# A change to a kernel

A Trainium2 kernel in raw Bass. Each change is traced through the code before it is run; then its result is given, and at the end why.

## The inputs

From the reference program:

~~~python
D_MODEL = 1024
BATCH = 1
SEQ = 256
DEPTH = 1
GRID_W = 64
CTX_LEN = 256
CONV_W = 3
M_HEADS = 4
M_HEAD_DIM = 128
M_WIDTH = M_HEADS * M_HEAD_DIM
M_CHUNK = 64
A_HEADS = 4
A_SUB_DIM = 64
A_V_DIM = 2 * A_SUB_DIM
A_WIDTH = A_HEADS * A_V_DIM
Q_BLOCK = 128
ROPE_BASE = 10000.0
ROPE_FREQS = A_SUB_DIM // 4
S_HEADS = 8
S_HEAD_DIM = 64
S_WIDTH = S_HEADS * S_HEAD_DIM
S_GROUPS = 2
S_STATE = 128
S_CHUNK = 64
S_CONV_DIM = S_WIDTH + 2 * S_GROUPS * S_STATE
D_FF = 2816
N_BRANCH = 3
N_MOD = 6
IN_SPLITS = (2 * M_WIDTH, M_WIDTH, M_WIDTH, 4 * M_HEADS, A_WIDTH, A_WIDTH, A_WIDTH, S_WIDTH, S_CONV_DIM, 2 * S_HEADS, N_BRANCH * D_MODEL)
D_IN = sum(IN_SPLITS)
NORM_EPS = 1e-6
DEPTH_2 = 2
EPS = 1e-6
DN_QK_HEADS = 8
DN_V_HEADS = 16
DN_HEAD_DIM = 128
DN_REP = DN_V_HEADS // DN_QK_HEADS
DN_KEY_W = DN_QK_HEADS * DN_HEAD_DIM
DN_VAL_W = DN_V_HEADS * DN_HEAD_DIM
DN_CONV_W = 2 * DN_KEY_W + DN_VAL_W
DN_IN_W = DN_CONV_W + DN_VAL_W + 4 * DN_V_HEADS
DN_CONV = 5
DN_CHUNK = 64
def setup_inputs(seed=0):
    out = dict(first_inputs(seed))
    for name, value in second_inputs(seed + 1).items():
        if name != "x":
            out[name + "_2"] = value
    return out
def setup_inputs(seed=0):
    import zlib
    import numpy as np
    out = dict(_drawn_inputs(seed))
    spreads = {}
    factors = {'norm1_g': 3.078,
     'norm2_g': 2.901,
     'm_conv_b': 8.0,
     'm_igate_b': 50.567,
     'm_norm_g': 7.459,
     'a_qnorm_g': 8.0,
     'a_knorm_g': 8.0,
     'a_lambda': 5.462,
     'a_subln_g': 5.267,
     's_conv_b': 7.396,
     's_d': 51.117,
     's_norm_g': 4.965,
     'norm1_g_2': 6.471,
     'norm2_g_2': 33.559,
     'final_g_2': 7.35,
     'dn_norm_g_2': 8.0,
     'att_qn_g_2': 8.0,
     'att_kn_g_2': 8.0}
    for name, (base, spread) in spreads.items():
        noise = np.random.default_rng([zlib.crc32(name.encode()), seed]).standard_normal(out[name].shape)
        drawn = base * np.exp(spread * noise) if base else spread * noise
        out[name] = jnp.asarray(drawn.astype(out[name].dtype))
    for name, factor in factors.items():
        out[name] = (out[name] * factor).astype(out[name].dtype)
    return out
~~~

## The kernel

This version passes the check below. Parts that the changes do not touch are left out, as marked.

~~~python
import itertools
import math
from contextlib import ExitStack
import numpy as np
import concourse.bass as bass
from concourse import mybir
F32 = mybir.dt.float32
U32 = mybir.dt.uint32
ALU = mybir.AluOpType
ACT = mybir.ActivationFunctionType
AX = mybir.AxisListType.X
D = 1024
# ... lines 13 to 42 left out
class Steps:
    def __init__(self, sems, name, by=1):
        self.sems, self.name, self.by = sems, name, by
# ... lines 46 to 49 left out
    def sem(self, key):
        return self.sems(self.name + "_" + stage(key))
    def up(self, *key):
# ... lines 53 to 60 left out
        return self.sem(key[0]), self.by
# ... lines 62 to 64 left out
    def of(self, *key):
        if self.counting:
            return None, 0
        at = self.table[key]
        return at if isinstance(at, tuple) else (self.sem(key[0]), at)
class Engine:
    def __init__(self, e, steps):
        self.e, self.steps, self.known = e, steps, {}
    def wait_ge(self, sem, n):
        if n > self.known.get(id(sem), 0):
            self.known[id(sem)] = n
            self.e.wait_ge(sem, n)
    def __call__(self):
        if self.steps.last:
            self.wait_ge(*self.steps.last)
        return self.e
# ... lines 81 to 89 left out
        self.aps, self.table = aps, {}
# ... lines 91 to 103 left out
class Ring:
    def __init__(self, aps, sems):
        self.aps, self.sems, self.end = aps, sems, {}
        self.reset()
    def reset(self):
        self.used, self.loaded = 0, 0
        self.count = [0] * len(self.aps)
        self.seen = [0] * len(self.aps)
    def use(self, p, kt, w):
        i = self.used % len(self.aps)
        self.seen[i] += 16
        p.wait_ge(self.sems[i], self.seen[i])
        self.used += 1
        return self.aps[i][:, 0:kt * w].rearrange("p (k n) -> p k n", k=kt)
    def done(self, *free, back=1):
        self.end[self.used - back] = free
    def lend(self):
        self.used += 1
        return self.used - 1
    def load(self, s, src, kt, w):
        i = self.loaded % len(self.aps)
        for f in self.end.get(self.loaded - len(self.aps), ()):
            s.wait_ge(*f)
        self.count[i] += 16
        self.loaded += 1
        s.e.dma_start(self.aps[i][:, 0:kt * w], src).then_inc(self.sems[i], 16)
    def skip(self):
        self.loaded += 1
# ... lines 132 to 158 left out
def weave_lag(gens, each=None, lag=1):
    live, gens, n = [], list(gens), 0
    while gens or live:
        if gens and n % lag == 0:
            live.append(gens.pop(0))
        n += 1
        for g in list(live):
            try:
                next(g)
            except StopIteration:
                live.remove(g)
        if each:
            each()
# ... lines 172 to 181 left out
def run(gen):
    for _ in gen:
        pass
class Kernel:
    def __init__(self, nc, I, out, stop=99):
        self.nc, self.I, self.out, self.stop = nc, I, out, stop
        self.ctx = ExitStack()
        made = {}
        def sems(name):
            if name not in made:
                made[name] = self.ctx.enter_context(nc.semaphore(name))
            return made[name]
        self.P, self.V, self.A, self.G = (Steps(sems, n) for n in ("pe", "dve", "act", "pool"))
        self.D = Steps(sems, "dma", 16)
# ... lines 196 to 200 left out
        slots = [self.alloc(4096) for _ in range(4)]
        self.rings = [Ring(slots[0:3], [sems(f"early{i}") for i in range(3)]),
                      Ring(slots, [sems(f"ring{i}") for i in range(4)])]
        self.rows_ring = Ring([slots[3][:, 0:2048], slots[3][:, 2048:4096]], [sems(f"wrow{i}") for i in range(2)])
        self.ring = self.rings[0]
        self.sems = sems
        self.memory()
    def alloc(self, n):
# ... lines 209 to 217 left out
    def row(self, name):
        o, l = RO[name]
        return self.rows[:, o:o + l]
    def memory(self):
        self.cols, self.rows = self.alloc(NCOL), self.alloc(NROW)
# ... lines 223 to 238 left out
    def all_done(self, e, stage):
        for S in (self.P, self.V, self.A, self.G):
            if S is not e.steps and (stage + ".end",) in S.table:
                e.wait_ge(*S.of(stage + ".end"))
    def sp_setup(self, s):
        I, D = self.I, self.D
        s.e.dma_start(self.cols, I["cols"]).then_inc(*D.up("cols.in", 0))
        s.e.dma_start(self.rows, I["rows"].to_broadcast([128, NROW])).then_inc(*D.up("rows.in", 0))
        s.e.dma_start(self.x[:, 0:2, :], I["ctx"][0].rearrange("(t p) n -> p t n", p=128)).then_inc(*D.up("ctx.in", 0))
        s.e.dma_start(self.x[:, 2:4, :], I["x"][0].rearrange("(t p) n -> p t n", p=128)).then_inc(*D.up("x.in", 0))
    def pool_setup(self, g):
        g.wait_ge(*self.D.of("cols.in", 0))
        g.wait_ge(*self.D.of("rows.in", 0))
# ... lines 252 to 258 left out
    def ready(self, e):
        e.wait_ge(*self.D.of("cols.in", 0))
        e.wait_ge(*self.D.of("rows.in", 0))
# ... lines 262 to 267 left out
    def pe_mod(self, p):
        def second(n):
            p.wait_ge(*self.A.of("mod.row", n))
# ... lines 271 to 274 left out
            t.then_inc(*self.P.up("mod.tr", n))
            self.banks.give(("mod.tr", n), self.V.of("mod.M", n))
        p.wait_ge(*self.A.of("set.cs", 0))
        for n in range(4):
            ch = self.ring.use(p, 8, 512)
            b = self.banks.take(p, "mod.mm", n)
            mm(p, b[0:2, :], [(self.cs[:, k, 0:2], ch[:, k, :]) for k in range(8)]).then_inc(*self.P.up("mod.mm", n))
# ... lines 282 to 287 left out
    def act_mod(self, a):
        for n in range(4):
            a.wait_ge(*self.P.of("mod.mm", n))
            if n > 1:
                a.wait_ge(*self.P.of("mod.tr", n - 2))
            act(a, self.mrow[n % 2][0:2, :], self.banks.at("mod.mm", n)[0:2, :], ACT.Copy
                ).then_inc(*self.A.up("mod.row", n))
    def dve_mod(self, v):
        for n in range(4):
            v.wait_ge(*self.P.of("mod.tr", n))
            v().tensor_tensor(self.M[0][:, 4 * n:4 * n + 4, :],
                              self.banks.at("mod.tr", n)[:, 0:8].rearrange("p (a b) -> p a b", b=2),
# ... lines 300 to 307 stand in the diff
        for r in range(lo, hi):
            s.e.dma_start(self.crow[r], self.I["crow"][r:r + 1, :].to_broadcast([128, 1024])
                          ).then_inc(*self.D.up("crow.in", r))
    def act_crow(self, a, lo, hi):
        for r in range(lo, hi):
            a.wait_ge(*self.D.of("crow.in", hi - 1))
            act(a, self.crow[r], self.crow[r], ACT.Silu).then_inc(*self.A.up("crow.silu", r))
    def dve_dots(self, v):
        V = self.V
        for n, (m, j0, conds) in enumerate(self.DOTS):
            w = self.rows_ring.use(v, 2, 1024)
            for j in range(2):
                for c, r in conds:
                    v.wait_ge(*self.A.of("crow.silu", r))
                    last = j == 1 and (c, r) == conds[-1]
                    v().tensor_tensor_reduce(self.spare, w[:, j, :], self.crow[r], 1.0, 0.0, ALU.mult, ALU.add,
                                             self.M[m][:, j0 + j, c:c + 1]
                                             ).then_inc(*(V.up("mod.dot", n) if last else V.up("mod.d")))
                    if last:
                        self.rows_ring.done(V.of("mod.dot", n))
                    if last and j0 == 46:
                        self.dve_bias(v, m)
                    yield
    def dve_bias(self, v, m):
        M, b = self.M[m], self.col(("b_mod", "ada_b0", "ada_b1")[m])
        for c, (lo, hi) in enumerate((((16, 48), (0, 0)), ((0, 48), (0, 48)), ((0, 48), (0, 16)))[m]):
            if hi:
                v().tensor_tensor(M[:, lo:hi, c], M[:, lo:hi, c], b[:, lo:hi], ALU.add).then_inc(*self.V.up("mod.b"))
# ... lines 336 to 350 left out
    def dve_norm(self, v, key, m, x, tiles, gname, M, shift, scale, hT):
        V, ab, nc = self.V, m["ab"], 2 if 0 in tiles else 1
# ... lines 353 to 357 left out
        for k in range(8):
            v.wait_ge(*self.P.of(key + ".tr", k))
            b = self.banks.at(key + ".tr", k)
            for lo, c in ((0, 1), (2, 0)):
                if lo in tiles:
# ... lines 363 to 365 left out
                    t.then_inc(*(V.up(key + ".hT", k) if lo == 2 or 2 not in tiles else V.up(key + ".hTc")))
# ... lines 367 to 415 left out
        for half in range(2):
# ... lines 417 to 422 left out
        for half in range(2):
# ... lines 424 to 435 left out
    def dve_transposes(self, v, key, dst, n, every=False):
# ... lines 437 to 457 left out
        V = self.V
# ... lines 459 to 469 left out
        V = self.V
# ... lines 471 to 501 left out
        P, V, A = self.P, self.V, self.A
# ... lines 503 to 524 left out
        P, V, A = self.P, self.V, self.A
# ... lines 526 to 562 left out
    def act_mgates(self, a, m):
        for d in range(2):
# ... lines 565 to 568 left out
            Fr = m["rows"][d]["Fr"]
# ... lines 570 to 573 left out
    def sp_mproj(self, s, rows):
        W = self.I["w_in"]
        self.ring.load(s, self.I["w_gate"], 8, 32)
        for c in range(4):
            self.ring.load(s, W[c], 8, 512)
            if c == 1:
# ... lines 580 to 595 stand in the diff
        ch = self.ring.use(p, 8, 32)
        b = self.banks.take(p, "mg.G")
        mm(p, b[0:32, :], [(ch[:, k, :], hT[:, k, :]) for k in range(8)]).then_inc(*P.up("mg.G", 0))
        self.ring.done(P.of("mg.G", 0))
        self.banks.give(("mg.G",), V.of("mg.G", 0))
        side = self.pe_mgates(p, m)
        for c, s in ((0, LAT), (1, ALL)):
            ch = self.ring.use(p, 8, 512)
            for _ in self.pe_channels(p, "ml.p", ch, hT, range(4), s, lambda j: V.of("ml.conv", j), 4 * c):
                next(side, None)
            self.ring.done(P.of("ml.p", 4 * c + 3))
        for name, tiles in (("v", (0, 1, 2, 3)), ("o", (2, 3))):
            ch = self.ring.use(p, 8, 512)
# ... lines 609 to 613 left out
        P, V, A = self.P, self.V, self.A
# ... lines 615 to 626 left out
        for _ in range(6):
# ... lines 628 to 632 left out
        P, V, A = self.P, self.V, self.A
# ... lines 634 to 646 left out
    def pe_mhead(self, p, m, n):
        P, V, A, w = self.P, self.V, self.A, n % 3
        i, h = divmod(n, 4)
        p.wait_ge(*A.of("ml.qk", 7))
        b = self.banks.take(p, "mh.qk", n)
        p.e.matmul(b, m["qT"][:, h, 128 * i:128 * i + 128], m["kT"][:, h, :], start=True, stop=True
                   ).then_inc(*P.up("mh.qk", n))
        self.banks.give(("mh.qk", n), V.of("mh.w1", n))
        for d in range(2):
            p.wait_ge(*V.of("mg.col", d))
            b = self.banks.take(p, "mh.a", n, d)
            p.e.matmul(b, self.ident[0:4, h:h + 1].to_broadcast([4, 128]), m["rows"][d]["ar"], start=True, stop=True
                       ).then_inc(*P.up("mh.a", n, d))
            self.banks.give(("mh.a", n, d), V.of("mh.d", n, d))
        yield
        yield
        p.wait_ge(*V.of("mh.w", n))
        b = self.banks.take(p, "mh.tr", n)
        for j in range(4):
            t = p.e.transpose(b[:, H4[j]], m["E"][w][0][:, H4[j]], self.ident)
        t.then_inc(*P.up("mh.tr", n))
        self.banks.give(("mh.tr", n), A.of("mh.wT", n))
        yield
        p.wait_ge(*A.of("mh.wT", n))
        p.wait_ge(*A.of("ml.v", 3))
        b = self.banks.take(p, "mh.y", n)
        mm(p, b[:, 0:128], [(m["PT"][w][:, j, :], m["v"][:, j, H4[h]]) for j in range(4)]).then_inc(*P.up("mh.y", n))
        self.banks.give(("mh.y", n), V.of("mh.y", n))
    def dve_mhead(self, v, m, n):
        P, V, A, G, w = self.P, self.V, self.A, self.G, n % 3
# ... lines 677 to 701 left out
    def act_mhead(self, a, m, n):
        w = n % 3
        for d in range(2):
            E = m["E"][w][d]
            a.wait_ge(*self.V.of("mh.d", n, d))
            act(a, E, E, ACT.Exp).then_inc(*self.A.up("mh.e", n, d))
        yield
        yield
        a.wait_ge(*self.P.of("mh.tr", n))
        if n > 2:
            a.wait_ge(*self.P.of("mh.y", n - 3))
        act(a, m["PT"][w], heads(self.banks.at("mh.tr", n), 4), ACT.Copy).then_inc(*self.A.up("mh.wT", n))
        yield
# ... lines 715 to 729 left out
        V, P = self.V, self.P
# ... lines 731 to 773 left out
        P, V, A = self.P, self.V, self.A
# ... lines 775 to 798 left out
    def dve_sgates(self, v, m):
        P, V, A = self.P, self.V, self.A
        s1, s2 = m["s1"], m["s2"]
        for d in range(2):
# ... lines 803 to 824 left out
            for n in range(2):
                seq, run = self.seen_from(d, n), None
                for j in reversed(seq):
                    if run is None:
# ... lines 829 to 831 left out
                        run = e["run"][n]
                        t = v().tensor_copy(run, tot[:, j:j + 1])
                    else:
                        ts(v, w[:, H4[j]], c[:, H4[j]], run, None, ALU.add, None).then_inc(*V.up("sg.wc"))
                        t = v().tensor_tensor(run, run, tot[:, j:j + 1], ALU.add)
                    t.then_inc(*(V.up("sg.run", d, n) if j == seq[0] else V.up("sg.runj")))
# ... lines 838 to 848 left out
    def act_sgates(self, a, m):
        A, V = self.A, self.V
        for d in range(2):
# ... lines 852 to 858 left out
            for n in range(2):
                a.wait_ge(*V.of("sg.run", d, n))
# ... lines 861 to 865 left out
                yield
# ... lines 867 to 876 stand in the diff
        ch = self.ring.use(p, 8, 512)
        for _ in self.pe_tokens(p, "sp.z", ch, hT, (2, 3), 512, lambda i: A.of("sp.z", i)):
            next(side, None)
        self.ring.done(P.of("sp.z", 3))
        free = lambda j: V.of("sp.conv", j)
        ch = self.ring.use(p, 8, 512)
        for _ in self.pe_channels(p, "sp.p", ch, hT, range(4), ALL, free):
            next(side, None)
        self.ring.done(P.of("sp.p", 3))
        ch = self.ring.use(p, 8, 512)
# ... lines 887 to 899 left out
        P, V, A = self.P, self.V, self.A
# ... lines 901 to 916 left out
        P, V, A = self.P, self.V, self.A
# ... lines 918 to 931 left out
    def pe_shead(self, p, m, i, h, by):
        P, V, A = self.P, self.V, self.A
        it, n = 2 + i, 8 * i + h
        for d in range(2):
            b = self.banks.take(p, "sh.s", n, d)
            p.e.matmul(b[:, 0:128], self.ident[0:8, h:h + 1].to_broadcast([8, 128]), m["d"][d]["S"][:, H4[it]],
                       start=True, stop=True).then_inc(*P.up("sh.s", n, d))
            self.banks.give(("sh.s", n, d), V.of("sh.d", n, d))
        yield
        yield
        p.wait_ge(*V.of("sh.w", n))
        p.e.matmul(by[:, 64 * h:64 * h + 64], m["E"][n % 3][2], m["xk"][:, it, 64 * h:64 * h + 64], start=True, stop=True
                   ).then_inc(*P.up("sh.y", n))
    def dve_shead(self, v, m, i, h):
        P, V, A, G = self.P, self.V, self.A, self.G
# ... lines 947 to 963 left out
    def act_shead(self, a, m, i, h):
        n = 8 * i + h
        for d in range(2):
            E = m["E"][n % 3][d]
            a.wait_ge(*self.V.of("sh.d", n, d))
            act(a, E, E, ACT.Exp).then_inc(*self.A.up("sh.e", n, d))
        yield
        yield
    def pool_shead(self, g, m, i, h):
        n = 8 * i + h
        for d in range(2):
# ... lines 975 to 977 left out
            g().affine_select(out=E, in_=E, compare_op=ALU.is_ge, fill=0.0, base=0, pattern=[[s, 128]],
# ... lines 979 to 985 stand in the diff
            p.wait_ge(*e)
        for i in range(2):
            by = self.banks.take(p, "so.by", i)
            for g in range(2):
                q = 2 * i + g
                b = self.banks.take(p, "so.cb", q)
                for j in range(4):
                    t = p.e.matmul(b[:, H4[j]], m["BT"][:, g, H4[j]], m["CT"][:, g, 128 * i:128 * i + 128],
                                   start=True, stop=True)
                t.then_inc(*P.up("so.cb", q))
                self.banks.give(("so.cb", q), A.of("so.cb", q))
                for d in range(2):
                    seq = self.seen_from(d, self.SORDER[d].index(2 + i) - 2)
                    bd = self.banks.take(p, "so.off", q, d)
                    for n, j in enumerate(seq):
                        p.wait_ge(*V.of("so.xw", q, d, n))
                        p.wait_ge(*A.of("so.cb", q))
# ... lines 1003 to 1009 stand in the diff
    def dve_sout(self, v, m, yT, each):
        P, V, A = self.P, self.V, self.A
# ... lines 1012 to 1014 left out
        for i in range(2):
            it = 2 + i
            for g in range(2):
# ... lines 1018 to 1038 left out
                weave_lag([self.dve_shead(v, m, i, 4 * g + hh) for hh in range(4)], each)
            v.wait_ge(*P.of("sh.y", 8 * i + 7))
            v().tensor_tensor(ys[:, i, :], ys[:, i, :], self.banks.at("so.by", i), ALU.add).then_inc(*V.up("so.yi", i))
# ... lines 1042 to 1045 left out
            v().tensor_tensor(ys[:, i, :], ys[:, i, :], m["z"][:, i, :], ALU.mult).then_inc(*V.up("so.yz"))
# ... lines 1047 to 1053 stand in the diff
                q = 2 * i + g
                a.wait_ge(*P.of("so.cb", q))
# ... lines 1056 to 1062 stand in the diff
            for q in range(2):
                weave_lag([self.pool_shead(g, m, i, 4 * q + hh) for hh in range(4)])
# ... lines 1065 to 1075 left out
        return r
# ... lines 1077 to 1087 stand in the diff
        lm = m["lm"][:, 0:128].rearrange("p (a c) -> p a c", a=2)
# ... lines 1089 to 1097 left out
        V = self.V
# ... lines 1099 to 1172 left out
        P, V, A, w = self.P, self.V, self.A, n % 3
# ... lines 1174 to 1199 left out
        P, V, A, w = self.P, self.V, self.A, n % 3
# ... lines 1201 to 1219 left out
        P, V, A, w = self.P, self.V, self.A, n % 3
# ... lines 1221 to 1249 left out
    def sp_gload(self, s, lo, hi):
        for c in range(lo, hi):
            self.ring.load(s, self.I["w_in"][10 + c], 8, 512)
    def sp_gstore(self, s, lo, hi):
        for n in range(lo, hi):
            c, i = divmod(n, 2)
            s.wait_ge(*self.A.of("mr.raw", n))
            s.e.dma_start(self.grest[:, i, 512 * c:512 * c + 512], self.gst[n % 2]
                          ).then_inc(*self.D.up(f"gout{'ab'[n % 2]}.out", n))
    def pe_gates(self, p):
        for c in range(6):
            ch = self.ring.use(p, 8, 512)
            for n, _ in enumerate(self.pe_tokens(p, f"mr.g{c}", ch, self.hT, (2, 3), 512,
                                                 lambda i: self.A.of("mr.raw", 2 * c + i - 2))):
                if n:
                    self.ring.done(self.P.of(f"mr.g{c}", 3))
                yield
    def act_gates_raw(self, a):
        for n in range(12):
            a.wait_ge(*self.P.of(f"mr.g{n // 2}", 2 + n % 2))
            if n > 1:
                a.wait_ge(*self.D.of(f"gout{'ab'[n % 2]}.out", n - 2))
            act(a, self.gst[n % 2], self.banks.at(f"mr.g{n // 2}", 2 + n % 2), ACT.Copy).then_inc(*self.A.up("mr.raw", n))
            yield
# ... lines 1274 to 1280 stand in the diff
        s.e.dma_start(m["sg"], self.grest).then_inc(*self.D.up("gback.in", 0))
# ... lines 1282 to 1288 stand in the diff
        P, V, A = self.P, self.V, self.A
        for half in range(2):
            for br in range(3):
                ch = self.ring.use(p, 4, 512)
                for i in range(2):
                    k_ = (half, br, i)
                    b = self.banks.take(p, "mr.b", *k_)
                    mm(p, b, [(yT[:, 4 * br + k, 128 * i:128 * i + 128], ch[:, k, :]) for k in range(4)]
                       ).then_inc(*P.up("mr.b", *k_))
                    self.banks.give(("mr.b", *k_), V.of("mr.m", *k_))
                self.ring.done(P.of("mr.b", half, br, 1))
# ... lines 1300 to 1303 left out
        for half in range(2):
# ... lines 1305 to 1314 left out
    def act_merge(self, a, m):
        A, P = self.A, self.P
        a.wait_ge(*self.D.of("gback.in", 0))
        for half in range(2):
            for br in range(3):
                s = m["sg"][:, :, 1024 * br + 512 * half:1024 * br + 512 * half + 512]
                act(a, s, s, ACT.Sigmoid).then_inc(*A.up("mr.g", half, br))
# ... lines 1322 to 1324 left out
    def dve_merge(self, v, m, some):
        P, V, A, x = self.P, self.V, self.A, self.x
        for half in range(2):
            for br in range(3):
                for i in range(2):
                    k_ = (half, br, i)
                    v.wait_ge(*P.of("mr.b", *k_))
                    v.wait_ge(*A.of("mr.g", half, br))
# ... lines 1333 to 1335 left out
                    v().tensor_tensor(m["tmp"] if br else dst, b, g_, ALU.mult).then_inc(*V.up("mr.m", *k_))
                    if br:
                        v().tensor_tensor(dst, dst, m["tmp"], ALU.add).then_inc(*V.up("mr.sum", *k_))
                some(4)
# ... lines 1340 to 1343 left out
        for half in range(2):
# ... lines 1345 to 1349 left out
                v().tensor_tensor(x[:, 2 + i, s], x[:, 2 + i, s], m["tmp"], ALU.add).then_inc(*V.up("mr.x"))
# ... lines 1351 to 1364 stand in the diff
        for c in range(11):
            ch = self.ring.use(p, 8, 512)
            run(self.pe_channels(p, "ff.up", ch, self.hT, range(4), LAT, lambda j: V.of("ff.conv", j), 4 * c))
            self.ring.done(P.of("ff.up", 4 * c + 3))
        bs = [self.banks.take(p, "ff.y", n) for n in range(4)]
        p.wait_ge(*V.of("ff.act", 21))
        for c in range(6):
            kt = 4 if c < 5 else 2
            ch = self.ring.use(p, kt, 1024)
# ... lines 1374 to 1379 left out
            self.ring.done(P.of("ff.y", c, 3))
        for n in range(4):
            self.banks.give(("ff.y", n), V.of("ff.yx", n))
    def dve_ffn(self, v, m, some):
        P, V, A, x = self.P, self.V, self.A, self.x
        self.dve_bcast(v, "ff", self.M[0][:, 40:48, 0], m["wide"])
        for j in range(44):
# ... lines 1387 to 1389 left out
            if j % 2:
                v.wait_ge(*A.of("ff.silu", j))
                v().tensor_tensor(m["act"][:, j // 2, :], acc[:, LAT], m["acc"][(j - 1) % 4][:, LAT], ALU.mult
                                  ).then_inc(*V.up("ff.act", j // 2))
                some(2)
        some(99)
        v.wait_ge(*A.of("ff.row", 1))
        for n in range(4):
            i, half = divmod(n, 2)
# ... lines 1399 to 1456 left out
        P, V, A, hT = self.P, self.V, self.A, self.hT
# ... lines 1458 to 1495 left out
        P, V, A, G = self.P, self.V, self.A, self.G
# ... lines 1497 to 1512 left out
        P, V, A, G = self.P, self.V, self.A, self.G
# ... lines 1514 to 1551 left out
        P, V, A, G = self.P, self.V, self.A, self.G
# ... lines 1553 to 1579 left out
        P, V, A, G = self.P, self.V, self.A, self.G
# ... lines 1581 to 1614 left out
        P, V, A = self.P, self.V, self.A
# ... lines 1616 to 1634 left out
        P, V, A = self.P, self.V, self.A
# ... lines 1636 to 1663 left out
        P, V, A, G = self.P, self.V, self.A, self.G
# ... lines 1665 to 1729 left out
        P, V, G = self.P, self.V, self.G
# ... lines 1731 to 1737 left out
        for _ in range(5):
            yield
    def dve_base(self, v, m, k):
        P, V, G = self.P, self.V, self.G
# ... lines 1742 to 1773 left out
        for _ in range(5):
            yield
    def pe_base(self, p, m, k):
# ... lines 1777 to 1780 left out
        p.e.matmul(b, m["block"], m["prod"][0], start=True, stop=True).then_inc(*self.P.up("in.ab", k))
# ... lines 1782 to 1786 left out
        P, V, A, G = self.P, self.V, self.A, self.G
# ... lines 1788 to 1822 left out
        P, V = self.P, self.V
# ... lines 1824 to 1859 left out
        for _ in range(4):
            yield
    def pool_inverse(self, g, m, k):
        P, V, G = self.P, self.V, self.G
        def block(l, d):
# ... lines 1865 to 1887 left out
        P, V, A, G = self.P, self.V, self.A, self.G
# ... lines 1889 to 1944 left out
        P, V, A, G = self.P, self.V, self.A, self.G
# ... lines 1946 to 2006 left out
        P, V, A = self.P, self.V, self.A
# ... lines 2008 to 2033 left out
        P, V, G = self.P, self.V, self.G
# ... lines 2035 to 2075 left out
        P, V, A = self.P, self.V, self.A
# ... lines 2077 to 2098 left out
        P, V, A, x = self.P, self.V, self.A, self.x
# ... lines 2100 to 2133 left out
    def mem_peer(self, layer, tiles):
# ... lines 2135 to 2158 left out
        r["uvsem"] = [self.sems(f"uv{layer}_{i}") for i in range(7)]
# ... lines 2160 to 2172 left out
    def act_query(self, a, m, k, c, lo, hi):
        t0 = m["t0"]
        for j in range(4):
            r = min(lo - t0, 1)
            a.wait_ge(*self.P.of(f"{k}.q{c}{r}", j))
            act(a, m["qry"][:, 4 * c + j, 128 * (lo - t0):128 * (hi - t0)],
                self.banks.at(f"{k}.q{c}{r}", j)[:, 128 * lo:128 * hi], ACT.Copy).then_inc(*self.A.up(k + ".q", c, r, j))
    def pe_select(self, p, m, k, n, wq):
        P, V, A, t0 = self.P, self.V, self.A, m["t0"]
# ... lines 2182 to 2198 left out
    def act_select(self, a, m, k, n):
        P, V, A, t0 = self.P, self.V, self.A, m["t0"]
# ... lines 2201 to 2208 left out
        for j in range(2):
            a.wait_ge(*P.of(k + ".h", n, j))
            if n > 1:
                a.wait_ge(*V.of(k + ".dot", n - 2, 127))
            act(a, m["ht"][n % 2][:, 512 * j:512 * j + 512], self.banks.at(k + ".h", n, j), ACT.Copy
                ).then_inc(*A.up(k + ".h", n, j))
    def act_gates(self, a, m, k, n):
        a.wait_ge(*self.V.of(k + ".g", n))
        act(a, m["gates"][n % 2], m["gates"][n % 2], ACT.Exp).then_inc(*self.A.up(k + ".g", n))
    SELECT = 16 * 3 + 1 + 2 + 8 * 3 + 2 * 4
    def dve_best16(self, v, m, k, a):
        V, s, top, tix = self.V, m["s16"][:, a, :], m["top"][:, a, :], m["tixu"][:, a, :]
# ... lines 2221 to 2228 left out
    def dve_select(self, v, m, k, n):
        P, V, A, G = self.P, self.V, self.A, self.G
# ... lines 2231 to 2239 left out
        for h in (0, 4):
            hh = slice(h, h + 4)
# ... lines 2242 to 2260 left out
        for c in range(2):
            for h in range(0, 8, 2):
                hh = slice(h, h + 2)
                v().tensor_tensor(c4[:, hh], bc(m["posf"][:, c, hh], 3, 16), iof[:, hh], ALU.is_equal
                                  ).then_inc(*V.up(k + ".i"))
                v().tensor_tensor(c4[:, hh], c4[:, hh], bc(i8[:, hh, c, :], 2, 16), ALU.mult).then_inc(*V.up(k + ".i"))
                red(v, ij[:, c, hh], c4[:, hh], ALU.add).then_inc(*V.up(k + ".i"))
# ... lines 2268 to 2279 left out
    def pe_peer(self, p, m, k):
        P, V, A, t0, nt = self.P, self.V, self.A, m["t0"], m["nt"]
# ... lines 2282 to 2290 left out
        for n in range(nt):
            by = [self.banks.take(p, k + ".y", n, half) for half in range(2)]
# ... lines 2293 to 2305 left out
    def pool_peer(self, g, m, k):
        P, V, G = self.P, self.V, self.G
        g().iota(m["iota"], pattern=[[1, 16]], base=0, channel_multiplier=0, allow_small_or_imprecise_dtypes=True
                 ).then_inc(*G.up(k + ".iota", 0))
        for n in range(m["nt"]):
            for ee in range(128):
                q = 128 * n + ee
                g.wait_ge(*V.of(k + ".idx", n))
                if q >= 7:
                    u, e = divmod(q - 7, 128)
                    g.wait_ge(*P.of(k + ".y", u, e))
                    g.wait_ge(*V.of(k + ".dot", u, e))
# ... lines 2318 to 2322 left out
    def dve_peer(self, v, m, k):
        P, V, A, t0, nt, M = self.P, self.V, self.A, m["t0"], m["nt"], self.M[1 + m["layer"]]
# ... lines 2325 to 2330 left out
        for n in range(nt):
            ahead = self.dve_select(v, m, k, n + 1) if n + 1 < nt else iter(())
            for ee in range(128):
# ... lines 2334 to 2339 left out
                v().tensor_tensor_reduce(self.spare, uv[:, 0:1024], m["ht"][n % 2], 1.0, 0.0, ALU.mult, ALU.add,
                                         m["acts"][:, ee:ee + 1]).then_inc(*V.up(k + ".dot", n, ee))
# ... lines 2342 to 2344 left out
                v().tensor_scalar(m["dg"][ee % 4], self.ident, m["coef"][n % 2][:, ee:ee + 1],
                                  m["gates"][n % 2][:, ee:ee + 1], ALU.mult, ALU.mult).then_inc(*V.up(k + ".dg", n, ee))
# ... lines 2347 to 2360 left out
    def act_peer(self, a, m, k):
        P, V, A, t0, nt = self.P, self.V, self.A, m["t0"], m["nt"]
# ... lines 2363 to 2369 left out
        for n in range(nt):
            for ee in range(128):
                if n + 1 < nt and ee == 8:
                    self.act_select(a, m, k, n + 1)
                a.wait_ge(*V.of(k + ".dot", n, ee))
# ... lines 2375 to 2399 left out
        for half in range(2):
            self.ring.load(s, self.I["att_wo"][half], 8, 512)
    def dve_rope2(self, v, key, m, x, nh, i):
        V, n = self.V, nh * 64
# ... lines 2404 to 2440 left out
        P, A, V = self.P, self.A, self.V
# ... lines 2442 to 2454 left out
        A, V = self.A, self.V
# ... lines 2456 to 2479 left out
        P, V, A, w = self.P, self.V, self.A, n % 3
# ... lines 2481 to 2504 left out
        P, V, A = self.P, self.V, self.A
# ... lines 2506 to 2518 left out
        P, V, A, w = self.P, self.V, self.A, n % 3
# ... lines 2520 to 2532 left out
        P, V = self.P, self.V
# ... lines 2534 to 2537 left out
        for half in range(2):
# ... lines 2539 to 2548 left out
        P, V, A, x = self.P, self.V, self.A, self.x
# ... lines 2550 to 2553 left out
        for half in range(2):
# ... lines 2555 to 2588 left out
        L = {}
# ... lines 2590 to 2618 left out
    def end(self, e, stage):
        e.steps.mark(stage + ".end")
    def after(self, e, stage):
        self.end(e, stage)
        self.all_done(e, stage)
# ... lines 2624 to 2641 stand in the diff
        self.sp_dnproj(s)
        self.all_done(s, "np")
        s.e.dma_start(L["dn"]["cm"], I["masks"]).then_inc(*D.up("masks.in", 0))
        xflat = self.x.rearrange("p t n -> p (t n)")
        s.e.dma_start(self.xrest, xflat).then_inc(*D.up("xrest.out", 0))
        for _ in range(3):
            ring.skip()
        ring.load(s, I["dn_w"][8], 8, 512)
        self.all_done(s, "re")
        s.wait_ge(*D.of("xrest.out", 0))
        s.e.dma_start(xflat, self.xrest).then_inc(*D.up("xback.in", 0))
        self.sp_dnout(s)
        if self.stop < 4:
            return
        self.sp_peer(s, L["q0"])
        for _ in range(3):
            ring.skip()
        if self.stop < 5:
            return
        self.sp_attn(s, L["a"])
        if self.stop < 6:
            return
        self.sp_peer(s, L["q1"])
        for _ in range(3):
            ring.skip()
        if self.stop < 7:
            return
        self.sp_final(s, L["fi"])
    def pe_program(self, p):
        L, P = self.L, self.P
        self.ring = self.rings[0]
        self.ready(p)
        self.pe_mod(p)
# ... lines 2675 to 2687 stand in the diff
        self.pe_dout(p, L["d"])
# ... lines 2689 to 2699 left out
        ring = self.all_slots()
# ... lines 2701 to 2724 left out
        weave_lag([self.pe_ahead(p, L["a"], n) for n in range(16)])
# ... lines 2726 to 2733 left out
    def all_slots(self):
        early, self.ring = self.rings
        for n in range(early.used - 3, early.used):
# ... lines 2737 to 2742 stand in the diff
                next(gen, None)
        return some
    def dve_program(self, v):
        L, V = self.L, self.V
# ... lines 2747 to 2750 left out
        some = self.several(self.dve_dots(v))
        m = L["m"]
        self.dve_mproj(v, m, some)
        weave_lag([self.dve_mhead(v, m, n) for n in range(8)])
# ... lines 2755 to 2806 left out
    def act_program(self, a):
        L, A, D, x = self.L, self.A, self.D, self.x
# ... lines 2809 to 2811 left out
        self.act_norm(a, "n1", L["n1"], x, [0, 1, 2, 3], [D.of(n, 0) for n in ("ctx.in", "ctx.in", "x.in", "x.in")])
# ... lines 2813 to 2826 stand in the diff
        self.act_dout(a, L["d"])
# ... lines 2828 to 2872 left out
    def pool_program(self, g):
        L, G = self.L, self.G
        self.pool_setup(g)
        m = L["m"]
        weave_lag([self.pool_mhead(g, m, n) for n in range(8)])
        self.after(g, "mo")
# ... lines 2879 to 2884 stand in the diff
        self.after(g, "n2")
# ... lines 2886 to 2906 left out
    def build(self):
        nc = self.nc
        self.xrest = nc.dram_tensor("x_rest", [128, 4096], F32, kind="Internal").ap()
        self.grest = nc.dram_tensor("gates_rest", [128, 2, 3072], F32, kind="Internal").ap()
        self.L = self.layout()
        programs = ((self.P, self.pe_program), (self.V, self.dve_program), (self.A, self.act_program),
                    (self.G, self.pool_program), (self.D, self.sp_program))
        for steps, program in programs:
            program(Engine(Count(), steps))
        for S, _ in programs:
            S.counting = False
            S.reset()
        self.banks.reset()
        for r in self.rings + [self.rows_ring]:
            r.reset()
        block = self.ctx.enter_context(nc.Block())
        @block.tensor
        def _(e):
            self.pe_program(Engine(e, self.P))
        @block.vector
        def _(e):
            self.dve_program(Engine(e, self.V))
        @block.scalar
        def _(e):
            self.act_program(Engine(e, self.A))
        @block.gpsimd
        def _(e):
            self.pool_program(Engine(e, self.G))
        @block.sync
        def _(e):
            self.sp_program(Engine(e, self.D))
STOP = 99
def build_program(nc, I, out):
    k = Kernel(nc, I, out, STOP)
    with k.ctx:
# ... lines 2942 to 2952 left out
def layout(i):
# ... lines 2954 to 2963 left out
    br = []
# ... lines 2965 to 2998 left out
    rows = dict(m_norm_g=f("m_norm_g"), a_qn=f("a_qnorm_g"), a_kn=f("a_knorm_g"), lam=f("a_lambda"),
# ... lines 3000 to 3031 left out
    arrays, I = {}, {}
    for name, a in o.items():
        arrays["in_" + name] = a
        I[name] = nc.dram_tensor("in_" + name, list(a.shape), F32, kind="ExternalInput").ap()
# ... lines 3036 to 3039 left out
~~~

## The check

Each version is built for the chip and then run in the instruction-level simulator with its race detector on. The run must end, and the outputs must be finite and agree with the reference within bounds. A version can fail by a data race, a semaphore race, a deadlock, NaN or inf, wrong values, a read of memory that it has not written, or a refusal by the build. The simulator fills memory that was never written with NaN and refuses most reads of bytes that still belong to an earlier tile.

## Change 1, to the kernel above

~~~diff
--- before.py
+++ after.py
@@ -300,8 +300,8 @@
                               bc(self.col("b_mod", 4 * n, 4), 2, 2), ALU.add).then_inc(*self.V.up("mod.M", n))
     DOTS = ([(0, 16 + 2 * c, ((0, 0),)) for c in range(16)] + [(1, 2 * c, ((0, 1), (1, 2))) for c in range(24)]
             + [(2, 2 * c, ((0, 1), (1, 2)) if c < 8 else ((0, 1),)) for c in range(24)])
-    def sp_dots(self, s):
-        for n in range(len(self.DOTS)):
+    def load_dots(self, s, lo, hi):
+        for n in range(lo, hi):
             self.rows_ring.load(s, self.I["w_rows"][n], 2, 1024)
             yield
     def sp_crow(self, s, lo, hi):
@@ -580,16 +580,7 @@
                 s.wait_ge(*self.V.of("n1.xn", 1))
                 self.sp_crow(s, 0, 1)
                 rows(2)
-            elif c == 2:
-                rows(4)
-        self.sp_gload(s, 0, 1)
-        rows(4)
-        self.sp_gload(s, 1, 2)
-        rows(6)
-        self.sp_gload(s, 2, 3)
-        for c in range(3, 6):
-            self.sp_gstore(s, 2 * c - 6, 2 * c - 4)
-            self.sp_gload(s, c, c + 1)
+        rows(14)
     def pe_mproj(self, p, m):
         P, V, A, hT = self.P, self.V, self.A, self.hT
         p.wait_ge(*V.of("n1.hT", 7))
@@ -867,10 +858,14 @@
     def sp_sproj(self, s, rows):
         for c in (7, 8, 9):
             self.ring.load(s, self.I["w_in"][c], 8, 512)
-            self.sp_gstore(s, 2 * c - 8, 2 * c - 6)
         self.all_done(s, "mo")
         self.sp_crow(s, 1, 3)
-        rows(4)
+        self.sp_gload(s, 0, 2)
+        rows(3)
+        for c in range(2, 6):
+            self.sp_gload(s, c, c + 1)
+            rows(1)
+            self.sp_gstore(s, 2 * c - 4, 2 * c - 2)
     def pe_sproj(self, p, m, Gm):
         P, V, A, hT = self.P, self.V, self.A, self.hT
         side = self.pe_sgates(p, m, Gm)
@@ -979,7 +974,7 @@
                               channel_multiplier=-s).then_inc(*self.G.up("sh.mask", n, d))
         yield
         yield
-    def pe_sout(self, p, m):
+    def pe_sout(self, p, m, each):
         P, V, A = self.P, self.V, self.A
         p.wait_ge(*A.of("sp.x", 7))
         for e in (A.of("sp.xk", 3), V.of("sp.xk", 2)):
@@ -1003,7 +998,7 @@
                         p.e.matmul(bd[:, 0:256], m["cb"][:, H4[j]], m["xw"][self.nth_xw(q, d, n) % 2], start=(n == 0),
                                    stop=(n == len(seq) - 1)).then_inc(*P.up("so.off", q, d, n))
                     self.banks.give(("so.off", q, d), V.of("so.dst", q, d))
-                weave_lag([self.pe_shead(p, m, i, 4 * g + hh, by) for hh in range(4)])
+                weave_lag([self.pe_shead(p, m, i, 4 * g + hh, by) for hh in range(4)], each)
             self.banks.give(("so.by", i), V.of("so.yi", i))
             p.wait_ge(*V.of("so.y", i))
             self.pe_transposes(p, f"so.t{i}", m["ys"][:, i, :], 4)
@@ -1047,7 +1042,7 @@
             self.dve_headnorm(v, f"so.hn{i}", heads(ys[:, i, :], 2), 2, 256, heads(self.row("s_norm_g"), 2),
                               heads(yd, 2), m["ss"]).then_inc(*V.up("so.y", i))
             self.dve_transposes(v, f"so.t{i}", yT[:, 8:12, 128 * i:128 * i + 128], 4)
-    def act_sout(self, a, m):
+    def act_sout(self, a, m, each):
         P, V, A = self.P, self.V, self.A
         for i in range(2):
             for g in range(2):
@@ -1056,7 +1051,7 @@
                 if q:
                     a.wait_ge(*V.of("sh.w", 4 * q - 1))
                 act(a, m["cb"], self.banks.at("so.cb", q), ACT.Copy).then_inc(*A.up("so.cb", q))
-                weave_lag([self.act_shead(a, m, i, 4 * g + hh) for hh in range(4)])
+                weave_lag([self.act_shead(a, m, i, 4 * g + hh) for hh in range(4)], each)
             self.act_headnorm(a, f"so.hn{i}", m["ss"], 256)
     def pool_sout(self, g, m):
         for i in range(2):
@@ -1077,11 +1072,12 @@
     def sp_dproj(self, s, m, rows):
         for c in (4, 5):
             self.ring.load(s, self.I["w_in"][c], 8, 512)
-            rows(2)
+            self.sp_gstore(s, 2 * c, 2 * c + 2)
+            rows(1)
         self.all_done(s, "so")
         s.e.dma_start(m["rope"], self.I["rope1"]).then_inc(*self.D.up("rope1.in", 0))
         self.ring.load(s, self.I["w_in"][6], 8, 512)
-        rows(3)
+        rows(2)
     def dve_lambda(self, v, m):
         V, l2 = self.V, m["l2"]
         lam = self.row("lam").rearrange("p (a b c) -> p a b c", a=2, b=2)
@@ -1274,7 +1270,7 @@
     def mem_merge(self):
         return dict(sg=self.a3(2, 3072), mg=self.a3(2, 1024), mt=self.a3(8, 256), tmp=self.alloc(512),
                     g1=self.alloc(1024), wide=self.mem_bcast())
-    def sp_merge(self, s, m, rows):
+    def sp_merge(self, s, m):
         self.all_done(s, "do")
         for k in (10, 11):
             s.wait_ge(*self.D.of(f"gout{'ab'[k % 2]}.out", k))
@@ -1282,7 +1278,6 @@
         for half in range(2):
             for br in range(3):
                 self.ring.load(s, self.I["w_branch"][br * 2 + half], 4, 512)
-                rows(2 if half + br == 0 else 1)
         for half in range(2):
             self.ring.load(s, self.I["w_out"][half], 8, 512)
     def pe_merge(self, p, m, yT):
@@ -1351,14 +1346,12 @@
     def mem_ffn(self):
         return dict(g2=self.alloc(1024), wide=self.mem_bcast(), act=self.a3(22, 256),
                     acc=[self.alloc(512) for _ in range(4)], tmp=self.alloc(512))
-    def sp_ffn(self, s, rows):
+    def sp_ffn(self, s):
         for c in range(11):
             self.ring.load(s, self.I["w_up"][c], 8, 512)
-            rows((0, 2, 1, 1, 1, 1, 1, 1, 1, 1, 1)[c])
         for c in range(6):
             kt = 4 if c < 5 else 2
             self.ring.load(s, self.I["w_down"][:, 4 * c:4 * c + kt, :].rearrange("p k n -> p (k n)"), kt, 1024)
-            rows((4, 5, 5, 5, 0, 0)[c])
     def pe_ffn(self, p, m):
         P, V = self.P, self.V
         self.pe_bcast(p, "ff", m["wide"])
@@ -2624,18 +2617,18 @@
     def sp_program(self, s):
         L, D, I = self.L, self.D, self.I
         self.ring = self.rings[0]
-        rows = self.several(self.sp_dots(s))
+        rows = self.several(self.load_dots(s, 0, 27))
         self.sp_setup(s)
         self.sp_mod(s)
         self.sp_mproj(s, rows)
         self.sp_sproj(s, rows)
         self.sp_dproj(s, L["d"], rows)
-        self.sp_merge(s, L["mr"], rows)
+        self.sp_merge(s, L["mr"])
         if self.stop < 2:
             return
         self.all_done(s, "n2")
         s.e.dma_start(self.x[:, 0:2, :], I["ctx_2"][0].rearrange("(t p) n -> p t n", p=128)).then_inc(*D.up("ctx2.in", 0))
-        self.sp_ffn(s, rows)
+        self.sp_ffn(s)
         if self.stop < 3:
             return
         ring = self.ring = self.rings[1]
@@ -2675,13 +2668,13 @@
         self.pe_norm(p, "n1", L["n1"], [0, 1, 2, 3])
         m = L["m"]
         self.pe_mproj(p, m)
-        gates = self.pe_gates(p)
-        weave_lag([self.pe_mhead(p, m, n) for n in range(8)], lambda: next(gates, None))
-        run(gates)
+        weave_lag([self.pe_mhead(p, m, n) for n in range(8)])
         self.pe_mout(p, m)
         self.after(p, "mo")
         self.pe_sproj(p, L["s"], m["Gm"])
-        self.pe_sout(p, L["s"])
+        gates = self.pe_gates(p)
+        self.pe_sout(p, L["s"], self.every(2, lambda: next(gates, None)))
+        run(gates)
         self.after(p, "so")
         self.pe_dproj(p, L["d"])
         weave_lag([self.pe_dhead(p, L["d"], n) for n in range(8)])
@@ -2737,6 +2730,13 @@
             self.ring.end[n % 3 - 4] = early.end[n]
         self.ring.end[-1] = (self.V.of("mod.dot", len(self.DOTS) - 1),)
         return self.ring
+    def every(self, k, f):
+        n = [0]
+        def each():
+            n[0] += 1
+            if n[0] % k == 0:
+                f()
+        return each
     def several(self, gen):
         def some(n=1):
             for _ in range(n):
@@ -2813,14 +2813,14 @@
         self.act_crow(a, 0, 1)
         m = L["m"]
         self.act_mproj(a, m)
-        gates = self.act_gates_raw(a)
-        weave_lag([self.act_mhead(a, m, n) for n in range(8)], lambda: next(gates, None))
-        run(gates)
+        weave_lag([self.act_mhead(a, m, n) for n in range(8)])
         self.act_mout(a, m)
         self.after(a, "mo")
         self.act_crow(a, 1, 3)
         self.act_sproj(a, L["s"])
-        self.act_sout(a, L["s"])
+        gates = self.act_gates_raw(a)
+        self.act_sout(a, L["s"], self.every(2, lambda: next(gates, None)))
+        run(gates)
         self.after(a, "so")
         self.act_dproj(a, L["d"])
         weave_lag([self.act_dhead(a, L["d"], n) for n in range(8)])
@@ -2879,6 +2879,7 @@
         self.pool_sout(g, L["s"])
         self.after(g, "so")
         self.after(g, "do")
+        self.load_dots(g, 27, len(self.DOTS))
         self.after(g, "mr")
         if self.stop < 3:
             return
~~~

### Trace

1. The diff, in order.
 - `sp_dots` becomes `load_dots(s, lo, hi)`, still containing `yield`; touches `rows_ring` slots and `wrow0`/`wrow1`.
 - `sp_mproj` loses its gate loads and stores; after the chunk loads it calls `rows(14)`.
 - `sp_sproj` drops its old store, then issues gate loads 0..5, stores 0..7 and seven rows.
 - `pe_sout` and `act_sout` take `each` for their head weaves.
 - `sp_dproj` stores tiles 8..11 and asks for 1+1+2 rows.
 - `sp_merge` and `sp_ffn` lose `rows`.
 - `sp_program` builds `several(self.load_dots(s, 0, 27))`.
 - `pe_program` and `act_program` move the gates generators from the mhead weave to the sout weave.
 - `every(k, f)` is new.
 - `pool_program` gets `self.load_dots(g, 27, len(self.DOTS))` after `after(g, "do")`.

2. Row total. `DOTS` has 16 + 24 + 24 = 64 entries. `dve_dots` still enumerates all of them, and each does `w = self.rows_ring.use(v, 2, 1024)`. So 64 uses need 64 loads.

3. Does SP draw exactly 27? `sp_mproj`: the printed `rows(2)` at c == 1, then `rows(14)`, gives 16. `sp_sproj`: `rows(3)` plus `rows(1)` for c = 2, 3, 4, 5 gives 7, total 23. `sp_dproj`: `rows(1)` twice, then `rows(2)`, gives 4, total 27. `several` does `next(gen, None)`, one load per step. Entries 0..26 are issued by SP and the count matches `load_dots(s, 0, 27)`. Lines 13 to 582 contain omitted parts, but the generator is bounded at 27, so SP cannot load more whatever they hold.

4. Who loads 27..63? The only candidate is the Pool line `self.load_dots(g, 27, len(self.DOTS))`. The body of `load_dots` is `for n in range(lo, hi): self.rows_ring.load(...)` followed by `yield`. A function with `yield` is a generator function: calling it builds a generator object and runs none of its body. The Pool line is a bare expression statement. It is not passed to `run`, which is where `for _ in gen: pass` would drive it, nor to `several` or a weave. The object is discarded. No DMA is started, `self.loaded` does not move and no `then_inc` is made. Nothing is emitted on Pool between `after(g, "do")` and `after(g, "mr")`.

5. Could the build notice? The counting pass fills `Steps` tables from `up` calls. `Ring.use` advances `used` and `seen` independently of `loaded`. `V.up("mod.dot", n)` is still called for all n by the DVE program, so `of("mod.dot", 63)` in `all_slots` resolves. The printed code holds no comparison of `loaded` with `used` for `rows_ring`. The kernel is emitted with unmatched waits.

6. Semaphore values by hand. `rows_ring` has two slots.
 - n = 0: i = 0, `seen[0]` = 16, satisfied by load 0.
 - n = 1: i = 1, `seen[1]` = 16, satisfied by load 1.
 - n = 25: i = 1, `seen[1]` = 13·16 = 208; the odd loads 1, 3, …, 25 number 13, giving 208, satisfied.
 - n = 26: i = 0, `seen[0]` = 14·16 = 224; the even loads 0..26 number 14, satisfied.
 - n = 27: i = 1, `seen[1]` = 14·16 = 224, but `wrow1` ends at 208. Nothing else printed increments `wrow1`; its only writer is `Ring.load`.
 
 The Vector wait at n = 27 is never met. The Trainium skill's hang page names an unsatisfiable semaphore wait as a usual cause of a kernel hang.

7. Is n = 27 reached at all? `some` on the Vector side drives `dve_dots`. `dve_merge` calls `some(4)` six times. `dve_ffn` calls `some(2)` per odd j and then `some(99)`. There are 16·2 + 40·4 + 8·2 = 208 yields: 16 entries with one condition, 32 with two (24 of m = 1 and 8 of m = 2), and 16 with one.

8. That total needs correcting. Each entry has two j and one or two conditions, so entries 0..15 yield 2 each (32), entries 16..47 yield 4 each (128), and entries 48..63 yield 2 each (32), for 192 in all. Entry 27 begins at 32 + 11·4 = 76 yields. The printed calls in merge and ffn alone give 24 + 44 + 99 = 167 steps, which passes 76 without any earlier call. So the wait at n = 27 is reached no later than the `some(99)` in `dve_ffn`, on every schedule where the run gets so far. The Vector queue is in order, so everything behind it, `ff.yx` included, stays unissued, and the ends of later stages never come.

9. Remaining places: gate traffic on SP. The early ring has three slots. Order of loads: 7, 8, 9, then gates 0..5, then 4, 5, 6. PE uses the `pe_sproj` chunks, then gates, then `pe_dproj`; two of the sproj uses sit before the omitted lines and one after, which agrees. Gate 2's load waits on the end of chunk 9; gate 3's waits on `mr.g0` tile 3; no load waits on itself.

10. Do the stores cover 0..11? In `sp_sproj`, c = 2..5 gives pairs (0,1), (2,3), (4,5), (6,7); `sp_dproj` c = 4, 5 gives (8,9), (10,11). All twelve are stored, and `sp_merge` waits for 10 and 11 before reading `grest` back.

11. Could the gates stall? `mr.raw` n waits for store n−2. Raw 4 needs store 2, issued after gate 3's load, which needs only gate 0 finished. Raw 10 needs store 8, issued after load 4, which needs gate 3 finished. No cycle shows among these three engines. The interleaved `rows(1)` waits for Vector dots, whose calls in sproj and sout are left out; this is undecided. It would also be a hang.

12. `every(2, ...)` on both engines: each weave passes `each`, and `run(gates)` drains the rest before `after(·, "so")`. The memory behind `gst` during the sout stage and the bank choice in `banks.take` are in omitted lines, so a race there cannot be settled. SP's loads of rows 16..18 follow `sp_crow(s, 1, 3)`, and `act_crow(a, 1, 3)` follows its own `"mo"` end, so the `crow.silu` waits have producers.

13. Weighing. The ranking puts the discarded generator first: 37 of 64 row loads never exist, and Vector waits for `wrow1` ≥ 224 with 208 the most it can hold. This holds on every schedule. A possible earlier block behind SP's rows, or an unseen overlap of `gst`, is only possible. The forecast is a deadlock with Vector stuck in `dve_dots` at n = 27.

Verdict before the run: it deadlocks (chance of passing: 2 in 100).

### Result

The version deadlocked.

~~~text
DeadlockException: Deadlock detected!
simulate(): machine quiescent with 40 timeline(s) still parked — deadlock:
  Core 0: DVE is stuck at I-11014 (EventSemaphore, just before kernel.py:323): wrow1 (Sem108) is 208 and must be >= 224. Everything found on this core that adds to it has run; SP I-32824 (DMACopy, kernel.py:129) is the last in program order.
  Core 0: PE is stuck at I-1105 (Matmult, kernel.py:140): dve_mr (Sem145) is 2 and must 
~~~

## Trying a fix

Step 4 found the fault. The Vector wait at line 323 is entry 27: `wrow1` holds 208 from SP's thirteen odd loads and needs 224. PE's `dve_mr` line, cut short, only follows. Pool must run the loads, each placed by its entry number.

~~~diff
--- before.py
+++ after.py
@@ -303,4 +303,5 @@
     def load_dots(self, s, lo, hi):
         for n in range(lo, hi):
+            self.rows_ring.loaded = n
             self.rows_ring.load(s, self.I["w_rows"][n], 2, 1024)
             yield
@@ -2880,5 +2881,5 @@
         self.after(g, "so")
         self.after(g, "do")
-        self.load_dots(g, 27, len(self.DOTS))
+        run(self.load_dots(g, 27, len(self.DOTS)))
         self.after(g, "mr")
         if self.stop < 3:
~~~

`run` emits loads 27 to 63. `build` traces Pool before SP, so without `loaded = n` entry 27 would take slot 0 and no wait; now it takes slot 1 after dot 25. Pool's `mr.end` likely keeps an old step count, because `end` emits nothing, so Vector need not wait for the loads there. Two DMA queues raising `wrow0` and `wrow1`, ordered through the dots, and later Pool work are the remaining risks. A pass is likely. Chance of passing: 84 in 100.

The patched version stopped with an error in the simulator.

~~~text
RuntimeError: Attempt to update semaphore #108 wrow1 in software dma but it must start at 0 and instead its value is 208
~~~

### A second try, on top of the first

The first try's cause holds: Pool now issues the loads. Its patch fell short, because Pool reuses SP's semaphores. `wrow1`, semaphore 108, stands at 208 after SP's thirteen odd loads, 1 to 25, of 16 each. Pool's software DMA for entry 27 would add to it, and the simulator wants a semaphore at 0 there. `wrow0` would meet the same at entry 28, holding 224. Pool's loads need two semaphores of their own over the same two slots. A second `Ring` supplies them: its slots are reversed, since entry 27 follows 25 in slot 1, its first two loads wait for dots 25 and 26, and `dve_dots` uses it from entry 27. Its counts must be reset in `build`. Setting `loaded` is then needless.

~~~diff
--- before.py
+++ after.py
@@ -203,4 +203,5 @@
                       Ring(slots, [sems(f"ring{i}") for i in range(4)])]
         self.rows_ring = Ring([slots[3][:, 0:2048], slots[3][:, 2048:4096]], [sems(f"wrow{i}") for i in range(2)])
+        self.late_ring = Ring(self.rows_ring.aps[::-1], [sems(f"wlate{i}") for i in range(2)])
         self.ring = self.rings[0]
         self.sems = sems
@@ -302,7 +303,10 @@
             + [(2, 2 * c, ((0, 1), (1, 2)) if c < 8 else ((0, 1),)) for c in range(24)])
     def load_dots(self, s, lo, hi):
+        ring = self.late_ring if lo else self.rows_ring
+        if lo:
+            for k in (1, 2):
+                ring.end[-k] = (self.V.of("mod.dot", lo - k),)
         for n in range(lo, hi):
-            self.rows_ring.loaded = n
-            self.rows_ring.load(s, self.I["w_rows"][n], 2, 1024)
+            ring.load(s, self.I["w_rows"][n], 2, 1024)
             yield
     def sp_crow(self, s, lo, hi):
@@ -317,5 +321,6 @@
         V = self.V
         for n, (m, j0, conds) in enumerate(self.DOTS):
-            w = self.rows_ring.use(v, 2, 1024)
+            ring = self.rows_ring if n < 27 else self.late_ring
+            w = ring.use(v, 2, 1024)
             for j in range(2):
                 for c, r in conds:
@@ -326,5 +331,5 @@
                                              ).then_inc(*(V.up("mod.dot", n) if last else V.up("mod.d")))
                     if last:
-                        self.rows_ring.done(V.of("mod.dot", n))
+                        ring.done(V.of("mod.dot", n))
                     if last and j0 == 46:
                         self.dve_bias(v, m)
@@ -2920,5 +2925,5 @@
             S.reset()
         self.banks.reset()
-        for r in self.rings + [self.rows_ring]:
+        for r in self.rings + [self.rows_ring, self.late_ring]:
             r.reset()
         block = self.ctx.enter_context(nc.Block())
~~~

`wlate0` and `wlate1` start at 0 and only Pool's loads raise them. Entry 27 waits for dot 25 and then lands in slot 1; each later load waits for the dot two entries back, and SP's later use of the slots still waits for dot 63. Two more semaphores must fit in the 256 on the core, of which some are reserved, and the total is not printed. Later Pool work behind the loads could also hide a fault. A pass is likely. Chance of passing: 82 in 100.

The patched version passed the check.

The pass confirms the cure: Pool's loads run, on semaphores of their own, and the change keeps its split of the rows. It takes two more semaphores. The simulator alone shows this; the patched version was not run on a chip. No run tested the reversed slots or the two seeded `end` entries alone. The 27 now stands in three places that must agree. That `mr.end` keeps an old count was a guess at left-out lines; the pass agrees with it but does not test it alone.

## Why change 1 failed

Calling a function that contains `yield` runs none of its body; that is plain Python. Before the change SP was the one loader: `several` drove its generator with `next`, and each row semaphore was raised from one engine's queue.

The first try showed a second fault. A semaphore that a software DMA raises must start at 0, says the simulator; the Trainium skill's page on DMA likewise asks for a dedicated semaphore that is 0 at its first use. A split of one ring's loads between SP and Pool in which both load the same slots therefore needs, for Pool's loads, semaphores that start at 0 as well as the right load position.

A chip would hang too: the loads are absent from the program, and the Trainium skill's page on debugging hangs lists unsatisfiable semaphore waits as a cause.

The trace in hindsight. Steps 4 and 6 decided it. The trace stopped at the missing loads and did not ask whether Pool may raise SP's semaphores, which the first try ran into.

Step 7, "16·2 + 40·4 + 8·2 = 208", is false: 32 entries have two conditions and 32 have one, so 64 + 128 = 192, as step 8 says.

Step 9, "two of the sproj uses sit before the omitted lines and one after", is false: all three `self.ring.use(p, 8, 512)` calls of `pe_sproj` are printed before them.

The result settles step 11's doubt: PE waits on `dve_mr`, so the gate and row traffic of the earlier stages did not stall. Step 12's `gst` and bank doubt rested on left-out lines; the patched version leaves the gate lines as they were and passed, so the check found no race there.

To carry over. When loads move to another engine through a helper that contains `yield`, check that every call of it is driven, count the loads issued per slot against the value its last wait needs, and, where the new engine is Pool, whose DMAs are software DMAs, give them semaphores of their own that start at 0.
